# A change to a kernel

A Trainium2 kernel in raw Bass. Each change is traced through the code before it is run; then its result is given, and at the end why.

## The inputs

From the reference program:

~~~python
D_MODEL = 2048
BATCH = 1
SEQ = 256
DEPTH = 1
HEAD_DIM = 128
HA = 8
HA_KV = 2
H_IDX = 16
D_IDX = 64
TOPK_MAX = 256
HB = 8
ROPE_THETA = 500000.0
ROT_A = HEAD_DIM // 4
ROT_IDX = D_IDX // 4
Q_BLOCK = 128
D_FF = -(-8 * D_MODEL // (3 * 256)) * 256
D_PLE = 256
EPS = 1e-6
NEG_INF = float('-inf')
SPLIT_SIZES = (
    HA * HEAD_DIM,
    HA_KV * HEAD_DIM,
    HA_KV * HEAD_DIM,
    H_IDX * D_IDX,
    D_IDX,
    H_IDX,
    HB * HEAD_DIM,
    HB * HEAD_DIM,
    HB * HEAD_DIM,
    HB,
    D_MODEL,
    D_MODEL,
)
N_IN = sum(SPLIT_SIZES)
kernel_name = 'hybrid_dsa_fox_gated_block'
_drawn_inputs = setup_inputs
def setup_inputs(seed: int = 0) -> dict:
    key = jax.random.key(seed)
    ks = jax.random.split(key, 17)
    f32 = jnp.float32
    def normal(k, shape, fan_in):
        return jax.random.normal(k, shape, f32) * fan_in ** -0.5
    def gain(k, shape):
        return 1.0 + 0.05 * jax.random.normal(k, shape, f32)
    wa = HA * HEAD_DIM
    wb = HB * HEAD_DIM
    return {
        'x': jax.random.normal(ks[0], (BATCH, SEQ, D_MODEL), f32),
        'p': jax.random.normal(ks[1], (DEPTH, BATCH, SEQ, D_PLE), f32),
        'positions': jnp.broadcast_to(jnp.arange(SEQ, dtype=jnp.int32), (BATCH, SEQ)),
        'g_mix': gain(ks[2], (DEPTH, D_MODEL)),
        'w_in': normal(ks[3], (DEPTH, D_MODEL, N_IN), D_MODEL),
        'b_f': 1.0 + 0.5 * jax.random.normal(ks[4], (DEPTH, HB), f32),
        'w_o_a': normal(ks[5], (DEPTH, wa, D_MODEL), wa),
        'w_o_b': normal(ks[6], (DEPTH, wb, D_MODEL), wb),
        'w_out': normal(ks[7], (DEPTH, D_MODEL, D_MODEL), D_MODEL),
        'g_ffn': gain(ks[8], (DEPTH, D_MODEL)),
        'w_ffn_gate': normal(ks[9], (DEPTH, D_MODEL, D_FF), D_MODEL),
        'w_ffn_up': normal(ks[10], (DEPTH, D_MODEL, D_FF), D_MODEL),
        'w_ffn_down': normal(ks[11], (DEPTH, D_FF, D_MODEL), D_FF),
        'g_ple': gain(ks[12], (DEPTH, D_MODEL)),
        'w_ple_gate': normal(ks[13], (DEPTH, D_MODEL, D_MODEL), D_MODEL),
        'w_ple_proj': normal(ks[14], (DEPTH, D_PLE, D_MODEL), D_PLE),
        'g_final': gain(ks[15], (D_MODEL,)),
    }
def setup_inputs(seed=0):
    import zlib
    import numpy as np
    out = dict(_drawn_inputs(seed))
    spreads = {}
    factors = {'g_ple': 7.262}
    for name, (base, spread) in spreads.items():
        noise = np.random.default_rng([zlib.crc32(name.encode()), seed]).standard_normal(out[name].shape)
        drawn = base * np.exp(spread * noise) if base else spread * noise
        out[name] = jnp.asarray(drawn.astype(out[name].dtype))
    for name, factor in factors.items():
        out[name] = (out[name] * factor).astype(out[name].dtype)
    return out
~~~

## The kernel

This version passes the check below. Parts that the changes do not touch are left out, as marked.

~~~python
import concourse.bass as bass
from concourse import mybir
F32 = mybir.dt.float32
F32R = mybir.dt.float32r
I32 = mybir.dt.int32
ALU = mybir.AluOpType
ACT = mybir.ActivationFunctionType
AX_X = mybir.AxisListType.X
ds = bass.ds
P = 128
D_MODEL, TOK, D_FF, D_PLE = 2048, 256, 5632, 256
HA, HA_KV, H_IDX, D_IDX, HB, HEAD = 8, 2, 16, 64, 8, 128
# ... lines 13 to 15 left out
KT = D_MODEL // P
KT_O = HA * HEAD // P
KT_FF = D_FF // P
KT_PLE = D_PLE // P
GROUP = 256
SLOTS = 4
KC = 4
WIDE = 512
KW = 2
CHUNK = KC * GROUP
# ... lines 26 to 51 left out
U_VA = U_KA + 1
U_GB = U_VA + 1
U_WO = U_GB + 8
U_OUT = U_WO + 8
U_FFN = U_OUT + 8
N_WIDE = D_MODEL // WIDE
N_FFN = D_FF // WIDE
# ... lines 59 to 68 stand in the diff
HOOK = 3
CLOSING = 4
QUAD = 32
QUADS = P // QUAD
MOVES = QUADS * QUADS
T_MIX, T_X, T_FF, T_PLE = 0, 4, 8, 8 + D_FF // WIDE
# ... lines 75 to 87 left out
    def step(self, ins):
        ins.then_inc(self.sem, 1)
        self.fixed += 1
        self.eng.wait_ge(self.sem, self.moving + self.fixed)
    def enter(self, i, steps, first=0):
        self.fixed -= first * steps
        self.start, self.steps, self.moving = self.fixed, steps, i * steps
# ... lines 95 to 97 left out
def hybrid_layer(nc, c_rows, x, p, positions, g_mix, w_in, b_f, w_o_a, w_o_b, w_out, g_ffn, w_ffn_gate,
# ... lines 99 to 105 left out
    wgate_t, wup_t, wdown_t = map(tiles_of, (w_ffn_gate, w_ffn_up, w_ffn_down))
    wpg_t, wpp_t = map(tiles_of, (w_ple_gate, w_ple_proj))
    base = (nc.sbuf_base + 31) // 32 * 32
    def sb(name, kb, shape, dt=F32):
        return nc.alloc_sbuf_tensor_at(name, [P, *shape], dt, offset=base + int(kb * 1024))
    x_tok = sb("x_tok", 0, [2, D_MODEL])
    heads_o = sb("heads_o", 16, [KT, 2 * TOK], F32R)
    xg = sb("xg", 16, [2, KT, TOK], F32R)
# ... lines 114 to 120 stand in the diff
    ang = sb("ang", 88, [2, TOK])
    ang_r = sb("ang_r", 90, [4, TOK])
    turn = sb("turn", 94, [2, TOK])
# ... lines 124 to 134 left out
    sig = sb("sig", 80, [2, WIDE])
    ple = sb("ple", 84, [2, WIDE])
    ws = sb("ws", 136, [SLOTS, CHUNK])
    hs = sb("hs", 152, [SLOTS, CHUNK], F32R)
    ls = sb("ls", 168, [SLOTS, CHUNK], F32R)
# ... lines 140 to 145 stand in the diff
    silu_g = sb("silu_g", 188, [2, WIDE])
    sq = sb("sq", 188, [2, WIDE])
    t_cols = sb("t_cols", 184, [QUADS, 4, 2, QUAD])
# ... lines 149 to 159 left out
    p_cols = sb("p_cols", 192, [KT_PLE, 2 * TOK], F32R)
# ... lines 161 to 169 left out
    sums = sb("sums", 206 + 1 / 32, [2])
# ... lines 171 to 177 left out
    rms = sb("rms", 206.4375, [3, 2, 2])
# ... lines 179 to 186 left out
    acc = nc.alloc_psum_tensor("acc", [P, 4, 512], F32)
    side = nc.alloc_psum_tensor("side", [P, 4, 512], F32)
    def x_bank(t):
        return (acc, side)[t % 4 // 2][:, 2 + t % 2, :]
    def by_tile(t):
        return t[:, :, :, :, :].rearrange("p a k b n -> p (k b) a n")
    def in_quads(t):
        return t.rearrange("p k (b a n) -> p (k b) a n", b=2, a=QUADS)
    def move_quads(eng, t, odd):
        eng.wait_ge(turned, 2 * t + 2)
        for a in range(QUADS):
            for q in range(odd, QUADS, 2):
                eng.dma_start(t_cols[QUAD * q:QUAD * (q + 1), a, :, :, :],
                              t_rows[QUAD * a:QUAD * (a + 1), q, :, :, :]).then_inc(moved, 16)
    S = nc.alloc_semaphore
# ... lines 202 to 209 left out
    h_split, l_split, chunk_used = S("h_split"), S("l_split"), S("chunk_used")
# ... lines 211 to 224 left out
    prob_ready, pt_done, pt_ready, pv_done, o_high, o_ready = map(S, (
        "prob_ready", "pt_done", "pt_ready", "pv_done", "o_high", "o_ready"))
    gate_out, gate_ready = S("gate_out"), S("gate_ready")
    merged, mix_s, mix_high, mix_ready = map(S, ("merged", "mix_s", "mix_high", "mix_ready"))
    x_new, x_sq, xg_high, xg_ready = map(S, ("x_new", "x_sq", "xg_high", "xg_ready"))
# ... lines 230 to 235 stand in the diff
    two_pi = 6.283185307179586
    rounder = 12582912.0
    small_after = {5: (0,), 7: (1, 2, 3)}
# ... lines 239 to 241 left out
    def _(sp):
        for n in range(N_WIDE):
            cols = slice(WIDE * n, WIDE * (n + 1))
            sp.dma_start(x_tok[:, :, cols], x_rows[:, :, cols]).then_inc(x_loaded[n], 16)
        sp.dma_start(bias_f[F_ROWS, :], b_f[0].rearrange("(h o) -> h o", o=1)).then_inc(bias_loaded, 16)
        def slot_free(u, j):
            sp.wait_ge(l_split, 4 * (u - 1) + j + 1)
        def load(j, src, n=CHUNK):
            parts = src.shape[1]
            sp.dma_start(ws[:, j, 0:n].rearrange("p (t n) -> p t n", t=parts), src).then_inc(w_loaded[j], 16)
# ... lines 252 to 275 left out
        for i in range(N_WIDE):
# ... lines 277 to 280 left out
            if i > 0:
                move_quads(sp, T_MIX + i - 1, 0)
        sp.wait_ge(o_ready, FREE + HEADS)
        sp.dma_start(p_tok[:, :, :], p_rows).then_inc(p_loaded, 16)
        for at, (n, c) in enumerate(OUT_ORDER):
            slot_free(U_OUT + at // SLOTS, at % SLOTS)
# ... lines 287 to 313 stand in the diff
            sp.wait_ge(y_ready_0, n + 1)
            sp.dma_start(out_rows[:, 0, cols], out_tok[:, 0, cols]).then_inc(out_stored, 16)
        for n, ready, count in ((3, y_ready_0, 3), (0, y_ready_1, 1), (2, y_ready_0, 4)):
            cols = slice(WIDE * n, WIDE * (n + 1))
            sp.wait_ge(ready, count)
            sp.dma_start(out_rows[:, 1, cols], out_tok[:, 1, cols]).then_inc(out_stored, 16)
        sp.wait_ge(out_stored, 6 * 16)
    @block.gpsimd
    def _(pool):
        chain = Count(pool, pool_step)
# ... lines 324 to 337 left out
        for at in (0, CAT - P):
# ... lines 339 to 369 left out
    def _(act):
        chain = Count(act, act_step)
        def split_high(u, j):
            act.wait_ge(w_loaded[j], 16 * u)
            act.wait_ge(chunk_used, 4 * (u - 1) + j + 1)
            act.activation(hs[:, j, :], ws[:, j, :], ACT.Copy).then_inc(h_split, 1)
# ... lines 376 to 378 left out
        def take_lo(u_done, g, pair, scale=1.0, bank=acc, dst=None, when=None):
# ... lines 380 to 447 left out
        def plain_units(u0, units, scale=1.0):
# ... lines 449 to 507 left out
        def split_chunks(first, n):
            for at in range(first, first + n):
                split_high(at // SLOTS, at % SLOTS)
        def split_and_move(first, t):
            split_chunks(first, 2)
            move_quads(act, t, 1)
            split_chunks(first + 2, 2)
# ... lines 515 to 529 left out
        def squares(stage, n):
            act.wait_ge(x_new, 4 * stage + n + 1)
            if stage + n > 0:
                act.wait_ge(x_sq, 8 * stage + 2 * n)
            for b in range(2):
                act.activation(sq[:, b, :], x_tok[:, b, WIDE * n:WIDE * (n + 1)], ACT.Square,
                               accum_out=parts_sq[:, stage, b, n:n + 1]).then_inc(x_sq, 1)
        def new_high(stage, n):
            act.wait_ge(moved, 16 * MOVES * ((T_X, T_PLE)[stage] + n + 1))
            for m in range(4):
                k = 4 * n + m
                act.activation(in_quads(xg[:, 0, k:k + 1, :]), by_tile(t_cols)[:, 2 * m:2 * m + 2], ACT.Copy,
                               scale=gains[:, KT * (stage + 1) + k:KT * (stage + 1) + k + 1]).then_inc(xg_high, 1)
# ... lines 543 to 548 stand in the diff
                mixed_high(N_WIDE - 1)
                act.wait_ge(p_t, 1)
                act.activation(p_cols[:, :, 0:TOK], side[:, 2, :].rearrange("p (m n) -> p m n", m=2), ACT.Copy).then_inc(p_high, 1)
# ... lines 552 to 607 stand in the diff
                root(1)
# ... lines 609 to 617 stand in the diff
        def last_gate(b):
            act.wait_ge(last_used, b + 1)
            ple_gate(n, b)
        def last_root(b, squares):
            act.wait_ge(x_sq, squares)
            act.wait_ge(sq_sum, 3)
            act.activation(rms[:, 2, 0, b:b + 1], parts_sq[:, 2, b, n:n + 1], ACT.Sqrt, bias=so_far[:, b:b + 1],
                           scale=1.0 / D_MODEL).then_inc(rms_sqrt, 1)
# ... lines 626 to 642 left out
    def _(dve):
        chain = Count(dve, dve_step)
        def split_low(u, j):
            dve.wait_ge(h_split, 4 * u + j + 1)
            dve.tensor_tensor(ls[:, j, :], ws[:, j, :], hs[:, j, :].bitcast(F32), ALU.subtract).then_inc(l_split, 1)
# ... lines 648 to 654 left out
        def combine(dst, g, pair, lo_count, scale=1.0, tables=False):
# ... lines 656 to 865 left out
        pair = U_VA % 2
# ... lines 867 to 871 left out
        def split_chunks(first, n):
            for at in range(first, first + n):
                split_low(at // SLOTS, at % SLOTS)
        def turn_quads(rows, at):
            for b in range(2):
                dve.transpose(t_rows[:, :, :, b, :].rearrange("p q k n -> p k q n"),
                              rows[:, b, at:at + WIDE].rearrange("p (k q n) -> p k q n", k=4, q=QUADS)).then_inc(turned, 1)
# ... lines 879 to 900 left out
        def new_low(stage, n):
            for m in range(4):
# ... lines 903 to 908 left out
                ins.then_inc(xg_ready, 1)
        def new_x(stage, n, pair):
            cols = slice(WIDE * n, WIDE * (n + 1))
            dve.tensor_tensor(x_tok[:, :, cols], acc[:, 2 * pair:2 * pair + 2, :], x_tok[:, :, cols], ALU.add).then_inc(x_new, 1)
            dve.wait_ge(x_new, 4 * stage + n + 1)
            turn_quads(x_tok, WIDE * n)
        def row_sums(stage):
            dve.wait_ge(x_sq, 8 * (stage + 1))
            dve.tensor_reduce(sum_sq[:, stage, :], parts_sq[:, stage, :, :], AX_X, ALU.add).then_inc(sq_sum, 1)
# ... lines 918 to 923 stand in the diff
                mixed_low(N_WIDE - 1)
                dve.wait_ge(p_high, 1)
                dve.tensor_tensor(p_cols[:, :, TOK:2 * TOK], two(side[:, 2, :]), p_cols[:, :, 0:TOK].bitcast(F32),
# ... lines 927 to 994 stand in the diff
                dve.wait_ge(ple_out, n + 1)
                dve.tensor_tensor(x_tok[:, :, cols], ple[:, :, :], x_tok[:, :, cols], ALU.add).then_inc(x_new, 1)
                if n == 0:
                    dve.wait_ge(g_out_loaded, 16)
                dve.wait_ge(x_new, 9 + n)
                for b in range(2):
                    dve.tensor_tensor(out_tok[:, b, cols], x_tok[:, b, cols], g_out[:, cols], ALU.mult).then_inc(y_scaled, 1)
        n = N_WIDE - 1
        cols = slice(WIDE * n, WIDE * (n + 1))
# ... lines 1004 to 1020 left out
        for half in range(2):
# ... lines 1022 to 1028 left out
        cols = slice(WIDE * 2, WIDE * 3)
        dve.tensor_scalar(out_tok[:, 1, cols], out_tok[:, 1, cols], rms[:, 2, 1, 1:2], None, ALU.mult).then_inc(y_ready_0, 1)
    @block.tensor
    def _(pe):
        def bank_free(g):
            pe.wait_ge(combined, g - 1)
        def consume(u, j, bank, banks, tiles, src, first, last, width=GROUP):
# ... lines 1036 to 1063 left out
        def unit(u, g, src, pair, between=None, needs=None):
# ... lines 1065 to 1130 left out
        def block_of(src, k, part, b):
            if src is hn or src is heads_o or src is p_cols:
                return src[:, k, part * TOK + b * P:part * TOK + (b + 1) * P]
            return src[:, part, k, b * P:(b + 1) * P]
        def by_token(at, slot, tiles, src, banks, first, last, width=WIDE):
# ... lines 1136 to 1140 left out
            def low_part(b):
                for q, k in enumerate(tiles):
                    mm = pe.matmul(banks[b], block_of(src, k, 0, b), ls[:, slot, q * width:(q + 1) * width],
                                   start=False, stop=last and q == len(tiles) - 1)
                return mm
            pe.wait_ge(h_split, at + 1)
            for b in range(2):
                high_part(b)
            pe.wait_ge(l_split, at + 1)
# ... lines 1150 to 1165 stand in the diff
                        mm = pe.matmul(banks[b], x_h, w_l, start=False, stop=c == chunks[-1] and q == KW - 1)
                mm.then_inc(last_used, 1)
        def pair_of(tensor, pair):
            return [tensor[:, 2 * pair + b, :] for b in range(2)]
# ... lines 1170 to 1234 left out
        for at, (n, c) in enumerate(OUT_ORDER):
            if c == 0 and n < 2:
                pe.wait_ge(merged, 2 * n + 5)
            elif c == 0:
                pe.wait_ge(x_new, n - 1)
            if n == 0:
                pe.wait_ge(mix_ready, c // 2 + 1)
            by_token(C_OUT + at, at % SLOTS, range(KW * c, KW * (c + 1)), mixed, pair_of(acc, (n + 1) % 2), c == 0, c == K_CH - 1)
            if at == HOOK:
                pe.wait_ge(merged, 6)
                pe.wait_ge(p_loaded, 16)
                for t in range(KT_PLE):
# ... lines 1247 to 1279 stand in the diff
                pe.wait_ge(x_new, 7 + n)
                if n == 0:
                    pe.wait_ge(p_ready, 1)
# ... lines 1283 to 1296 stand in the diff
    rows = np.zeros((P, 4), np.float32)
    def frequencies(half):
        return np.float32(THETA) ** (-np.arange(half, dtype=np.float32) / np.float32(half))
    for rot, col, starts in ((ROT_A, 0, (0,)), (ROT_IDX, 2, (0, D_IDX))):
        half = rot // 2
        for at in starts:
# ... lines 1303 to 1323 left out
~~~

## The check

Each version is built for the chip and then run in the instruction-level simulator with its race detector on. The run must end, and the outputs must be finite and agree with the reference within bounds. A version can fail by a data race, a semaphore race, a deadlock, NaN or inf, wrong values, a read of memory that it has not written, or a refusal by the build. The simulator fills memory that was never written with NaN and refuses most reads of bytes that still belong to an earlier tile. The race detector takes semaphore waits and drains, with what follows from them, as order. Queue order serves between TensorE's matmuls and transposes, except in the row-tile case below; on another engine it does not order a compute instruction's write after an earlier compute instruction's read, whatever the distance. It also counts as data races, when nothing orders them, two engines on one PSUM bank and 32-partition quadrant, reads included; two matmuls from different row tiles of one tiling mode into one bank and quadrant; and two Pool instructions in which different Q7 cores both read or both write the same 16 partitions, the cores being counted from each operand's start partition. A wait on an engine's compute instruction covers its earlier compute instructions. Most reads of SBUF or PSUM bytes last written under another tensor's name are refused, padding included.

## Change 1, to the kernel above

~~~diff
--- before.py
+++ after.py
@@ -59,10 +59,25 @@
 C_WO, C_OUT, C_FFN = 4 * U_WO, 4 * U_OUT, 4 * U_FFN
 K_CH = KT // KW
 FF_CH = KT_FF // KW
-C_DOWN = C_FFN + 2 * K_CH * N_FFN
 PLE_CH = K_CH + 1
-C_PLE = C_DOWN + FF_CH * N_WIDE
-C_END = C_PLE + PLE_CH * N_WIDE
+W_SLOTS, H_SLOTS = 12, 6
+HALVES = (6, N_FFN - 6)
+GROUPS = 2
+BLOCKS_AT = (2, 10)
+PLAIN, MIXED = 2 * K_CH, 2 * K_CH + 2 * GROUPS
+T_AT = tuple(at + e for at in BLOCKS_AT for e in (2, 3))
+DOWN_CH = tuple(2 * units for units in HALVES)
+I_DOWN_0 = PLAIN + MIXED * (HALVES[0] - 1)
+I_REST = I_DOWN_0 + DOWN_CH[0] * N_WIDE
+I_DOWN_1 = I_REST + MIXED * HALVES[1]
+I_PLE = I_DOWN_1 + DOWN_CH[1] * N_WIDE
+I_END = I_PLE + PLE_CH * N_WIDE
+def unit_at(u):
+    if u == 0:
+        return 0
+    return PLAIN + MIXED * (u - 1) if u < HALVES[0] else I_REST + MIXED * (u - HALVES[0])
+SUMS = {unit_at(u) + at for u in range(1, N_FFN) for at in T_AT}
+LOADS = [sum(j % W_SLOTS == i % W_SLOTS and j not in SUMS for j in range(i + 1)) for i in range(I_END)]
 OUT_ORDER = [(n, c) for n in range(D_MODEL // WIDE) for c in range(K_CH)]
 OUT_ORDER[6:10] = [(1, 0), (1, 1), (0, 6), (0, 7)]
 OUT_DONE = [OUT_ORDER.index((n, K_CH - 1)) + 1 for n in range(D_MODEL // WIDE)]
@@ -114,7 +129,14 @@
     junk = sb("junk", 16, [2, D_MODEL])
     hn = sb("hn", 48, [KT, 2 * TOK], F32R)
     mixed = sb("mixed", 48, [2, KT, TOK], F32R)
-    ff = sb("ff", 48, [2, KT_FF, TOK], F32R)
+    ff = sb("ff", 48, [2, 4 * HALVES[0], TOK], F32R)
+    x_sum = sb("x_sum", 88, [GROUPS, 2, 2, P])
+    s_sum = sb("s_sum", 92, [4, GROUPS, P])
+    xs = sb("xs", 96, [2, 4, GROUPS, P], F32R)
+    e_g = sb("e_g", 104, [3, WIDE])
+    h_ring = sb("h_ring", 112, [H_SLOTS, CHUNK], F32R)
+    w_ring = sb("w_ring", 136, [W_SLOTS, CHUNK])
+    l_ring = sb("l_ring", 136, [W_SLOTS, CHUNK], F32R)
     gates = sb("gates", 80, [2, 2, D_MODEL])
     q_idx = sb("q_idx", 80, [KT_O, TOK])
     rope = sb("rope", 104, [4, 2 * TOK])
@@ -140,6 +162,7 @@
     lo = sb("lo", 184, [2, 2 * TOK])
     mix_b = sb("mix_b", 184, [2, WIDE])
     ff_tok = sb("ff_tok", 184, [2, WIDE])
+    e_u = sb("e_u", 184, [2, WIDE])
     s_a = sb("s_a", 188, [2 * TOK])
     s_b = sb("s_b", 190, [2 * TOK])
     mix_a = sb("mix_a", 188, [2, WIDE])
@@ -230,6 +253,10 @@
     sq_sum, rms_sqrt, rms_ready = S("sq_sum"), S("rms_sqrt"), S("rms_ready")
     p_t, p_high, p_ready = S("p_t"), S("p_high"), S("p_ready")
     turned, moved = S("turned"), S("moved")
+    ring_loaded = [S(f"ring_loaded{j}") for j in range(W_SLOTS)]
+    t_sum, s_summed, xs_high, xs_ready = map(S, ("t_sum", "s_summed", "xs_high", "xs_ready"))
+    e_first, e_step, e_ready = S("e_first"), S("e_step"), S("e_ready")
+    gate_sum, up_sum, x_half = S("gate_sum"), S("up_sum"), S("x_half")
     ff_silu, ff_s, ff_high, ff_ready = map(S, ("ff_silu", "ff_s", "ff_high", "ff_ready"))
     last_used, ple_sig, ple_out, y_scaled = S("last_used"), S("ple_sig"), S("ple_out"), S("y_scaled")
     y_ready_0, y_ready_1 = S("y_ready_0"), S("y_ready_1")
@@ -287,27 +314,64 @@
             load(at % SLOTS, wout_t[:, KW * c:KW * (c + 1), WIDE * n:WIDE * (n + 1)])
             if at % K_CH == K_CH - 1:
                 move_quads(sp, T_MIX + N_WIDE - 1 + at // K_CH, 0)
-        with sp.Fori(0, N_FFN) as i:
-            for half, w in enumerate((wgate_t, wup_t)):
-                for c in range(K_CH):
-                    slot_free(U_FFN + 2 * half + c // SLOTS + i * 4, c % SLOTS)
-                    load(c % SLOTS, w[:, KW * c:KW * (c + 1), ds(i * WIDE, WIDE)])
-                if half == 0:
-                    move_quads(sp, T_FF - 1 + i, 0)
+        def load_piece(i, src):
+            if i < SLOTS:
+                sp.wait_ge(l_split, C_FFN - SLOTS + i + 1)
+            elif i < 2 * SLOTS:
+                sp.wait_ge(chunk_used, C_FFN - 2 * SLOTS + i + 1)
+            else:
+                sp.wait_ge(chunk_used, C_FFN - W_SLOTS + i + 1)
+            j = i % W_SLOTS
+            sp.dma_start(w_ring[:, j, :].rearrange("p (t n) -> p t n", t=src.shape[1]), src).then_inc(ring_loaded[j], 16)
+        def load_gate(i, u, c):
+            load_piece(i, wgate_t[:, KW * c:KW * (c + 1), WIDE * u:WIDE * (u + 1)])
+        def load_up(i, u, c):
+            load_piece(i, wup_t[:, KW * c:KW * (c + 1), WIDE * u:WIDE * (u + 1)])
+        def load_unit(u):
+            i = unit_at(u)
+            load_gate(i, u, 2)
+            load_gate(i + 1, u, 3)
+            load_gate(i + 2, u, 0)
+            load_up(i + 3, u, 0)
+            for c in range(4, K_CH):
+                load_gate(i + 2 + c, u, c)
+            load_gate(i + 10, u, 1)
+            load_up(i + 11, u, 1)
+            load_up(i + 14, u, 2)
+            load_up(i + 15, u, 3)
+            if u != HALVES[0]:
+                move_quads(sp, T_FF + u - 1, 0)
+            for c in range(4, K_CH):
+                load_up(i + 12 + c, u, c)
+        def load_down(half, n, c):
+            i, k = (I_DOWN_0, I_DOWN_1)[half] + DOWN_CH[half] * n + c, 4 * HALVES[0] * half + KW * c
+            load_piece(i, wdown_t[:, k:k + KW, WIDE * n:WIDE * (n + 1)])
+        for c in range(K_CH):
+            load_gate(c, 0, c)
+        move_quads(sp, T_FF - 1, 0)
+        for c in range(K_CH):
+            load_up(K_CH + c, 0, c)
+        for u in range(1, HALVES[0]):
+            load_unit(u)
         for n in range(N_WIDE):
-            for c in range(FF_CH):
-                at = C_DOWN + FF_CH * n + c
-                slot_free(at // SLOTS, at % SLOTS)
-                load(at % SLOTS, wdown_t[:, KW * c:KW * (c + 1), WIDE * n:WIDE * (n + 1)])
-                if c == K_CH - 1:
-                    move_quads(sp, T_PLE - 1 + n, 0)
+            for c in range(DOWN_CH[0]):
+                load_down(0, n, c)
+                if n == 1 and c == 2:
+                    move_quads(sp, T_FF + HALVES[0] - 1, 0)
+        for u in range(HALVES[0], N_FFN):
+            load_unit(u)
+        for n in range(N_WIDE):
+            for c in range(DOWN_CH[1]):
+                load_down(1, n, c)
+                if n > 0 and c == 4:
+                    move_quads(sp, T_PLE - 2 + n, 0)
         for n in range(N_WIDE):
             cols = slice(WIDE * n, WIDE * (n + 1))
             for c in range(PLE_CH):
-                at = C_PLE + PLE_CH * n + c
-                slot_free(at // SLOTS, at % SLOTS)
-                load(at % SLOTS, wpp_t[:, :, cols] if c == 0 else wpg_t[:, KW * (c - 1):KW * c, cols])
-                if n == 0 and c == K_CH - 1:
+                load_piece(I_PLE + PLE_CH * n + c, wpp_t[:, :, cols] if c == 0 else wpg_t[:, KW * (c - 1):KW * c, cols])
+                if n == 0 and c == 4:
+                    move_quads(sp, T_PLE + N_WIDE - 2, 0)
+                if n == 1 and c == 5:
                     move_quads(sp, T_PLE + N_WIDE - 1, 0)
         for n in range(2):
             cols = slice(D_MODEL // 2 * n, D_MODEL // 2 * (n + 1))
@@ -543,6 +607,30 @@
         def root(stage):
             act.wait_ge(sq_sum, stage + 1)
             act.activation(rms[:, stage, 0, :], sum_sq[:, stage, :], ACT.Sqrt, bias=eps[:, 0:1], scale=1.0 / D_MODEL).then_inc(rms_sqrt, 1)
+        def piece_high(i):
+            j = i % W_SLOTS
+            act.wait_ge(ring_loaded[j], 16 * LOADS[i])
+            if i >= H_SLOTS:
+                act.wait_ge(chunk_used, C_FFN - H_SLOTS + i + 1)
+            act.activation(h_ring[:, i % H_SLOTS, :], w_ring[:, j, :], ACT.Copy).then_inc(h_split, 1)
+        def piece_highs(first, n):
+            for i in range(first, first + n):
+                piece_high(i)
+        def upper_high(i):
+            j, upper = i % W_SLOTS, slice(WIDE, CHUNK)
+            act.wait_ge(ring_loaded[j], 16 * LOADS[i])
+            act.wait_ge(chunk_used, C_FFN - H_SLOTS + i + 1)
+            act.activation(h_ring[:, i % H_SLOTS, upper], w_ring[:, j, upper], ACT.Copy).then_inc(h_split, 1)
+        def sums_high(i, sums):
+            act.wait_ge(t_sum, sums)
+            act.wait_ge(chunk_used, C_FFN - H_SLOTS + i + 1)
+            act.activation(h_ring[:, i % H_SLOTS, :], w_ring[:, i % W_SLOTS, :], ACT.Copy).then_inc(h_split, 1)
+        def blocks_high(u, g):
+            i, sums = unit_at(u) + BLOCKS_AT[g], 3 * (GROUPS * (u - 1) + g)
+            piece_high(i)
+            upper_high(i + 1)
+            sums_high(i + 2, sums + 1)
+            sums_high(i + 3, sums + 3)
         for n in range(N_WIDE):
             split_and_move(C_OUT + 8 * n + 4, T_MIX + N_WIDE - 1 + n)
             if n == 0:
@@ -552,56 +640,102 @@
             else:
                 squares(0, n - 1)
                 new_high(0, n - 1)
-            split_chunks(C_OUT + 8 * n + 8, 4)
-        def ff_pair(i, step, first=False):
-            u = U_FFN + 4 * step + i * 8
-            c = step + i * 2
-            split_high(u + 1, 0)
-            split_high(u + 1, 1)
-            move_quads(act, T_FF - 1 + c, 1)
-            split_high(u + 1, 2)
-            split_high(u + 1, 3)
-            if first:
-                squares(0, 3)
-                new_high(0, 3)
-                root(0)
-            else:
-                ff_hi(c - 1)
-            for j in range(SLOTS):
-                split_high(u + 2, j)
-            if first:
-                act.wait_ge(rms_ready, 1)
+            if n < N_WIDE - 1:
+                split_chunks(C_OUT + 8 * n + 8, 4)
+            else:
+                piece_highs(0, 4)
+        def ff_hi(u):
+            act.wait_ge(moved, (u + T_FF + 1) * (16 * MOVES))
+            t = 4 * (u % HALVES[0])
+            act.activation(in_quads(ff[:, 0, t:t + 4, :]), by_tile(t_cols), ACT.Copy).then_inc(ff_high, 1)
+        def next_highs(u):
+            if u in (HALVES[0] - 1, N_FFN - 1):
+                piece_highs(unit_at(u) + MIXED, 2)
+            else:
+                piece_highs(unit_at(u + 1), 2)
+        def next_blocks(u):
+            if u in (HALVES[0] - 1, N_FFN - 1):
+                piece_highs(unit_at(u) + MIXED + 2, 4)
+            else:
+                blocks_high(u + 1, 0)
+        def ff_unit(u):
+            i = unit_at(u)
+            piece_highs(i + 6, 3)
+            if u != HALVES[0]:
+                move_quads(act, T_FF + u - 1, 1)
+            piece_high(i + 9)
+            if u != HALVES[0]:
+                ff_hi(u - 1)
+            blocks_high(u, 1)
+            piece_highs(i + 14, MIXED - 14)
+            act.wait_ge(chunk_used, C_FFN + i + 14)
+            act.wait_ge(ff_s, u)
+            act.activation(e_g[:, 0, :], side[:, 0, :], ACT.Copy).then_inc(e_first, 1)
+            next_highs(u)
+            act.wait_ge(gate_sum, u)
             for b in range(2):
-                ins = act.activation(silu_g[:, b, :], acc[:, 2 + b, :], ACT.Silu, scale=rms[:, 0, 1, b:b + 1])
+                ins = act.activation(e_g[:, 2 * b, :], e_g[:, 2 * b, :], ACT.Silu, scale=rms[:, 0, 1, b:b + 1])
             ins.then_inc(ff_silu, 1)
-            for j in range(SLOTS):
-                split_high(u + 3, j)
-            for j in range(SLOTS):
-                split_high(u + 4, j)
-        def ff_hi(c):
-            act.wait_ge(moved, (c + T_FF + 1) * (16 * MOVES))
-            act.activation(in_quads(ff[:, 0, ds(c * 4, 4), :]), by_tile(t_cols), ACT.Copy).then_inc(ff_high, 1)
-        ff_pair(0, 0, first=True)
-        with act.Fori(0, (N_FFN - 1) // 2) as i:
-            ff_pair(i, 1)
-            ff_pair(i, 2)
+            next_blocks(u)
+        piece_highs(4, 2)
+        move_quads(act, T_FF - 1, 1)
+        piece_highs(6, 2)
+        squares(0, 3)
+        new_high(0, 3)
+        root(0)
+        piece_highs(8, 6)
+        act.wait_ge(rms_ready, 1)
+        act.wait_ge(chunk_used, C_FFN + K_CH)
+        for b in range(2):
+            ins = act.activation(silu_g[:, b, :], acc[:, 2 + b, :], ACT.Silu, scale=rms[:, 0, 1, b:b + 1])
+        ins.then_inc(ff_silu, 1)
+        act.wait_ge(s_summed, 1)
+        act.activation(xs[:, 0, :, :, :], s_sum[:, :, :, :], ACT.Copy).then_inc(xs_high, 1)
+        piece_highs(14, 2)
+        next_highs(0)
+        next_blocks(0)
+        for u in range(1, HALVES[0]):
+            ff_unit(u)
         for n in range(N_WIDE):
-            at = C_DOWN + FF_CH * n
-            split_and_move(at + 4, T_PLE - 1 + n)
+            i = I_DOWN_0 + DOWN_CH[0] * n
+            piece_highs(i + 6, 3)
             if n == 0:
+                move_quads(act, T_FF + HALVES[0] - 1, 1)
+            piece_high(i + 9)
+            if n == 0:
+                ff_hi(HALVES[0] - 1)
+            piece_highs(i + 10, 2)
+            if n < N_WIDE - 1:
+                piece_highs(i + DOWN_CH[0], H_SLOTS)
+        piece_highs(I_REST, 2)
+        blocks_high(HALVES[0], 0)
+        for u in range(HALVES[0], N_FFN):
+            ff_unit(u)
+        for n in range(N_WIDE):
+            i = I_DOWN_1 + DOWN_CH[1] * n
+            if n == 0:
+                piece_highs(i + 6, 3)
+                move_quads(act, T_PLE - 1, 1)
+                piece_high(i + 9)
                 ff_hi(N_FFN - 1)
             else:
+                piece_highs(i + 4, 2)
+                move_quads(act, T_PLE - 1 + n, 1)
+                piece_highs(i + 6, 2)
                 squares(1, n - 1)
                 new_high(1, n - 1)
-            split_chunks(at + 8, FF_CH - 4)
+                piece_highs(i + 8, 2)
+            piece_highs(i + DOWN_CH[1], 4)
         def ple_gate(n, b):
             act.activation(sig[:, b, :], acc[:, 2 * ((n + 1) % 2) + b, :], ACT.Sigmoid, scale=rms[:, 1, 1, b:b + 1]).then_inc(ple_sig, 1)
         for n in range(N_WIDE):
-            at = C_PLE + PLE_CH * n
+            i = I_PLE + PLE_CH * n
             if n > 0:
-                split_chunks(at + 4, 4)
+                piece_highs(i + 4, 4)
             if n == 0:
-                split_and_move(at + 4, T_PLE + N_WIDE - 1)
+                piece_highs(i + 4, 2)
+                move_quads(act, T_PLE + N_WIDE - 1, 1)
+                piece_highs(i + 6, 2)
                 squares(1, 3)
                 new_high(1, 3)
                 act.dma_start(g_out[:, :], g_final.partition_broadcast(P)).then_inc(g_out_loaded, 16)
@@ -609,9 +743,9 @@
                 act.wait_ge(rms_ready, 2)
             else:
                 squares(2, n - 1)
-            split_chunks(at + 8, min(5, C_END - at - 8))
+            piece_highs(i + 8, min(5, I_END - i - 8))
             if n < N_WIDE - 1:
-                act.wait_ge(chunk_used, at + PLE_CH)
+                act.wait_ge(chunk_used, C_FFN + i + PLE_CH)
                 ple_gate(n, 0)
                 ple_gate(n, 1)
         n = N_WIDE - 1
@@ -918,6 +1052,48 @@
         def inverse(stage):
             dve.wait_ge(rms_sqrt, stage + 1)
             dve.reciprocal(rms[:, stage, 1, :], rms[:, stage, 0, :]).then_inc(rms_ready, 1)
+        def piece_low(i):
+            j = i % W_SLOTS
+            dve.wait_ge(h_split, C_FFN + i + 1)
+            dve.tensor_tensor(l_ring[:, j, :], w_ring[:, j, :], h_ring[:, i % H_SLOTS, :].bitcast(F32),
+                              ALU.subtract).then_inc(l_split, 1)
+        def piece_lows(first, n):
+            for i in range(first, first + n):
+                piece_low(i)
+        def upper_low(i):
+            j, upper = i % W_SLOTS, slice(WIDE, CHUNK)
+            dve.wait_ge(h_split, C_FFN + i + 1)
+            dve.tensor_tensor(l_ring[:, j, upper], w_ring[:, j, upper], h_ring[:, i % H_SLOTS, upper].bitcast(F32),
+                              ALU.subtract).then_inc(l_split, 1)
+        def halves(t):
+            return t.rearrange("p (m n) -> p m n", m=2)
+        def sums_1_3(u, g):
+            i = unit_at(u) + BLOCKS_AT[g]
+            j, t = i % W_SLOTS, (i + 2) % W_SLOTS
+            for e in range(2):
+                dve.wait_ge(ring_loaded[j + e], 16 * LOADS[i + e])
+            dve.wait_ge(chunk_used, C_FFN - W_SLOTS + i + 3)
+            by_block = w_ring[:, j:j + 2, :].rearrange("p e (m n) -> p (e m) n", m=2)
+            dve.tensor_tensor(halves(w_ring[:, t, :]), by_block[:, 0:4:3, :], by_block[:, 2:3, :].broadcast_to([P, 2, WIDE]),
+                              ALU.subtract).then_inc(t_sum, 1)
+        def sum_2(u, g):
+            i, sums = unit_at(u) + BLOCKS_AT[g], 3 * (GROUPS * (u - 1) + g)
+            dve.wait_ge(chunk_used, C_FFN - W_SLOTS + i + 4)
+            dve.wait_ge(t_sum, sums + 1)
+            dve.tensor_tensor(w_ring[:, (i + 3) % W_SLOTS, 0:WIDE], w_ring[:, (i + 1) % W_SLOTS, WIDE:CHUNK],
+                              w_ring[:, (i + 2) % W_SLOTS, 0:WIDE], ALU.add).then_inc(t_sum, 1)
+        def sum_4(u, g):
+            i, sums = unit_at(u) + BLOCKS_AT[g], 3 * (GROUPS * (u - 1) + g)
+            t = (i + 3) % W_SLOTS
+            dve.wait_ge(t_sum, sums + 2)
+            dve.tensor_tensor(w_ring[:, t, WIDE:CHUNK], w_ring[:, i % W_SLOTS, WIDE:CHUNK], w_ring[:, t, 0:WIDE],
+                              ALU.subtract).then_inc(t_sum, 1)
+        def blocks_low(u, g):
+            i = unit_at(u) + BLOCKS_AT[g]
+            dve.wait_ge(t_sum, 3 * (GROUPS * (u - 1) + g + 1))
+            piece_low(i)
+            upper_low(i + 1)
+            piece_low(i + 2)
         for n in range(N_WIDE):
             split_chunks(C_OUT + 8 * n + 4, 4)
             if n == 0:
@@ -927,68 +1103,150 @@
                                   ALU.subtract).then_inc(p_ready, 1)
             else:
                 new_low(0, n - 1)
-            split_chunks(C_OUT + 8 * n + 8, 4)
+            if n < N_WIDE - 1:
+                split_chunks(C_OUT + 8 * n + 8, 4)
+            else:
+                piece_lows(0, 4)
             dve.wait_ge(chunk_used, C_OUT + OUT_DONE[n])
             new_x(0, n, (n + 1) % 2)
-        def ff_pair(i, step, first=False):
-            u = U_FFN + 4 * step + i * 8
-            c = step + i * 2
-            for j in range(SLOTS):
-                split_low(u + 1, j)
-            if first:
-                new_low(0, 3)
-                row_sums(0)
-                inverse(0)
-                dve.wait_ge(rms_ready, 1)
-            else:
-                ff_low(c - 1)
-            for j in range(SLOTS):
-                split_low(u + 2, j)
-            for j in range(SLOTS):
-                split_low(u + 3, j)
-            for j in range(SLOTS):
-                split_low(u + 4, j)
-            dve.wait_ge(ff_silu, c + 1)
-            dve.wait_ge(chunk_used, 4 * (u + 4))
-            if first:
-                dve.wait_ge(xg_ready, KT)
-            else:
-                dve.wait_ge(ff_ready, c)
+        def ff_low(u):
+            dve.wait_ge(ff_high, u + 1)
+            t = 4 * (u % HALVES[0])
+            dve.tensor_tensor(in_quads(ff[:, 1, t:t + 4, :]), by_tile(t_cols),
+                              in_quads(ff[:, 0, t:t + 4, :].bitcast(F32)), ALU.subtract).then_inc(ff_ready, 1)
+        def up_result(u):
+            dve.wait_ge(chunk_used, C_FFN + unit_at(u) + MIXED)
+            dve.tensor_tensor(e_u[:, :, :], e_u[:, :, :], acc[:, 0:2, :], ALU.add).then_inc(up_sum, 1)
+            dve.wait_ge(up_sum, u)
+            dve.wait_ge(ff_silu, u + 1)
             for b in range(2):
-                ins = dve.scalar_tensor_tensor(ff_tok[:, b, :], acc[:, b, :], rms[:, 0, 1, b:b + 1], silu_g[:, b, :],
+                ins = dve.scalar_tensor_tensor(e_u[:, b, :], e_u[:, b, :], rms[:, 0, 1, b:b + 1], e_g[:, 2 * b, :],
                                                ALU.mult, ALU.mult)
             ins.then_inc(ff_s, 1)
-            dve.wait_ge(ff_s, c + 1)
-            turn_quads(ff_tok, 0)
-        def ff_low(c):
-            dve.wait_ge(ff_high, c + 1)
-            dve.tensor_tensor(in_quads(ff[:, 1, ds(c * 4, 4), :]), by_tile(t_cols),
-                              in_quads(ff[:, 0, ds(c * 4, 4), :].bitcast(F32)), ALU.subtract).then_inc(ff_ready, 1)
-        ff_pair(0, 0, first=True)
-        with dve.Fori(0, (N_FFN - 1) // 2) as i:
-            ff_pair(i, 1)
-            ff_pair(i, 2)
+            dve.wait_ge(ff_s, u + 1)
+            turn_quads(e_u, 0)
+        def ff_unit(u):
+            i = unit_at(u)
+            last = u in (HALVES[0] - 1, N_FFN - 1)
+            piece_low(i + 6)
+            sums_1_3(u, 1)
+            piece_low(i + 7)
+            sum_2(u, 1)
+            piece_low(i + 8)
+            sum_4(u, 1)
+            piece_low(i + 9)
+            if u != HALVES[0]:
+                ff_low(u - 1)
+            blocks_low(u, 1)
+            piece_lows(i + 13, MIXED - 13)
+            dve.wait_ge(e_first, u)
+            dve.wait_ge(ff_ready, u)
+            steps = 3 * (u - 1)
+            dve.tensor_tensor(e_g[:, 1, :], e_g[:, 0, :], side[:, 1, :], ALU.add).then_inc(e_step, 1)
+            if not last:
+                sums_1_3(u + 1, 0)
+            dve.wait_ge(e_step, steps + 1)
+            dve.tensor_tensor(e_g[:, 2, :], e_g[:, 1, :], side[:, 2, :], ALU.add).then_inc(e_step, 1)
+            if not last:
+                sum_2(u + 1, 0)
+            dve.wait_ge(e_step, steps + 2)
+            dve.tensor_tensor(e_u[:, :, :], e_g[:, 1:3, :], side[:, 3:4, :].broadcast_to([P, 2, WIDE]),
+                              ALU.subtract).then_inc(e_ready, 1)
+            s = i + MIXED if last else unit_at(u + 1)
+            piece_low(s)
+            dve.wait_ge(e_ready, u)
+            dve.tensor_tensor(e_g[:, 0:3:2, :], e_g[:, 0:3:2, :], acc[:, 2:4, :], ALU.add).then_inc(gate_sum, 1)
+            if last:
+                piece_lows(s + 1, 4)
+            else:
+                sum_4(u + 1, 0)
+                piece_low(s + 1)
+                blocks_low(u + 1, 0)
+            up_result(u)
+            piece_low(s + 5)
+        piece_lows(4, 4)
+        new_low(0, 3)
+        row_sums(0)
+        inverse(0)
+        piece_lows(8, 4)
+        dve.wait_ge(xg_ready, 2 * GROUPS)
+        chain.step(dve.tensor_tensor(x_sum[:, :, :, :, :].rearrange("p g k b n -> p (g k) (b n)"), xg[:, 0, 0:2 * GROUPS, :].bitcast(F32),
+                                     xg[:, 1, 0:2 * GROUPS, :].bitcast(F32), ALU.add))
+        chain.step(dve.tensor_tensor(s_sum[:, 0, :, :], x_sum[:, :, 0, 1, :], x_sum[:, :, 1, 1, :], ALU.add))
+        chain.step(dve.tensor_tensor(s_sum[:, 1, :, :], s_sum[:, 0, :, :], x_sum[:, :, 0, 0, :], ALU.subtract))
+        chain.step(dve.tensor_tensor(s_sum[:, 2, :, :], x_sum[:, :, 0, 0, :], x_sum[:, :, 0, 1, :], ALU.subtract))
+        dve.tensor_tensor(s_sum[:, 3, :, :], x_sum[:, :, 1, 0, :], s_sum[:, 1, :, :], ALU.subtract).then_inc(s_summed, 1)
+        piece_lows(12, 4)
+        dve.wait_ge(xs_high, 1)
+        dve.tensor_tensor(xs[:, 1, :, :, :], s_sum[:, :, :, :], xs[:, 0, :, :, :].bitcast(F32), ALU.subtract).then_inc(xs_ready, 1)
+        sums_1_3(1, 0)
+        sum_2(1, 0)
+        piece_low(PLAIN)
+        sum_4(1, 0)
+        piece_low(PLAIN + 1)
+        blocks_low(1, 0)
+        dve.wait_ge(rms_ready, 1)
+        dve.wait_ge(ff_silu, 1)
+        dve.wait_ge(chunk_used, C_FFN + PLAIN)
+        dve.wait_ge(xg_ready, KT)
+        for b in range(2):
+            ins = dve.scalar_tensor_tensor(ff_tok[:, b, :], acc[:, b, :], rms[:, 0, 1, b:b + 1], silu_g[:, b, :],
+                                           ALU.mult, ALU.mult)
+        ins.then_inc(ff_s, 1)
+        dve.wait_ge(ff_s, 1)
+        turn_quads(ff_tok, 0)
+        piece_low(PLAIN + 5)
+        for u in range(1, HALVES[0]):
+            ff_unit(u)
+        strip_banks = [side[:, 0:2, :], side[:, 2:4, :], acc[:, 2:4, :], acc[:, 0:2, :]]
         for n in range(N_WIDE):
-            at = C_DOWN + FF_CH * n
-            split_chunks(at + 4, 4)
+            i = I_DOWN_0 + DOWN_CH[0] * n
+            piece_lows(i + 6, 4)
             if n == 0:
+                ff_low(HALVES[0] - 1)
+            piece_lows(i + 10, 2)
+            if n < N_WIDE - 1:
+                piece_lows(i + DOWN_CH[0], 5)
+            else:
+                sums_1_3(HALVES[0], 0)
+                sum_2(HALVES[0], 0)
+                piece_low(I_REST)
+                sum_4(HALVES[0], 0)
+                piece_low(I_REST + 1)
+                blocks_low(HALVES[0], 0)
+            cols = slice(WIDE * n, WIDE * (n + 1))
+            dve.wait_ge(chunk_used, C_FFN + i + DOWN_CH[0])
+            dve.tensor_tensor(x_tok[:, :, cols], strip_banks[n], x_tok[:, :, cols], ALU.add).then_inc(x_half, 1)
+            piece_low(i + DOWN_CH[0] + 5)
+        for u in range(HALVES[0], N_FFN):
+            ff_unit(u)
+        dve.wait_ge(x_half, N_WIDE)
+        for n in range(N_WIDE):
+            i = I_DOWN_1 + DOWN_CH[1] * n
+            if n == 0:
+                piece_lows(i + 6, 4)
                 ff_low(N_FFN - 1)
             else:
+                piece_lows(i + 4, 4)
                 new_low(1, n - 1)
-            split_chunks(at + 8, FF_CH - 4)
-            dve.wait_ge(chunk_used, at + FF_CH)
-            new_x(1, n, (n + 1) % 2)
+                piece_lows(i + 8, 2)
+            piece_lows(i + DOWN_CH[1], 4)
+            cols = slice(WIDE * n, WIDE * (n + 1))
+            dve.wait_ge(chunk_used, C_FFN + i + DOWN_CH[1])
+            dve.tensor_tensor(x_tok[:, :, cols], strip_banks[n], x_tok[:, :, cols], ALU.add).then_inc(x_new, 1)
+            dve.wait_ge(x_new, 4 + n + 1)
+            turn_quads(x_tok, WIDE * n)
         dve.wait_ge(x_new, 8)
         for n in range(N_WIDE):
-            at = C_PLE + PLE_CH * n
+            i = I_PLE + PLE_CH * n
             pair = (n + 1) % 2
             cols = slice(WIDE * n, WIDE * (n + 1))
-            split_chunks(at + 4, 4)
+            piece_lows(i + 4, 4)
             if n == 0:
                 new_low(1, 3)
                 row_sums(1)
                 inverse(1)
-            split_chunks(at + 8, min(5, C_END - at - 8))
+            piece_lows(i + 8, min(5, I_END - i - 8))
             if n < N_WIDE - 1:
                 dve.wait_ge(ple_sig, 2 * n + 2)
                 dve.tensor_tensor(ple[:, :, :], sig[:, :, :], side[:, 2 * pair:2 * pair + 2, :], ALU.mult).then_inc(ple_out, 1)
@@ -1150,16 +1408,29 @@
             for b in range(2):
                 mm = low_part(b)
             mm.then_inc(chunk_used, 1)
-        def closing_chunks(at, chunks, src, banks):
+        def piece_by_token(i, tiles, src, banks, first, last):
+            slot, low_slot = i % H_SLOTS, i % W_SLOTS
+            pe.wait_ge(h_split, C_FFN + i + 1)
+            for b in range(2):
+                for q, k in enumerate(tiles):
+                    for part in range(2):
+                        pe.matmul(banks[b], block_of(src, k, part, b), h_ring[:, slot, q * WIDE:(q + 1) * WIDE],
+                                  start=first[b] and q == 0 and part == 0, stop=False)
+            pe.wait_ge(l_split, C_FFN + i + 1)
+            for b in range(2):
+                for q, k in enumerate(tiles):
+                    mm = pe.matmul(banks[b], block_of(src, k, 0, b), l_ring[:, low_slot, q * WIDE:(q + 1) * WIDE],
+                                   start=False, stop=last and q == len(tiles) - 1)
+            mm.then_inc(chunk_used, 1)
+        def closing_chunks(i, chunks, src, banks):
             for b in range(2):
                 for c in chunks:
-                    slot = (at + c) % SLOTS
                     if b == 0:
-                        pe.wait_ge(h_split, at + c + 1)
-                        pe.wait_ge(l_split, at + c + 1)
+                        pe.wait_ge(h_split, C_FFN + i + c + 1)
+                        pe.wait_ge(l_split, C_FFN + i + c + 1)
                     for q in range(KW):
-                        k = KW * (c - 1) + q
-                        w_h, w_l = (t[:, slot, q * WIDE:(q + 1) * WIDE] for t in (hs, ls))
+                        k, at = KW * (c - 1) + q, slice(q * WIDE, (q + 1) * WIDE)
+                        w_h, w_l = h_ring[:, (i + c) % H_SLOTS, at], l_ring[:, (i + c) % W_SLOTS, at]
                         x_h, x_l = (block_of(src, k, part, b) for part in range(2))
                         pe.matmul(banks[b], x_h, w_h, start=False, stop=False)
                         pe.matmul(banks[b], x_l, w_h, start=False, stop=False)
@@ -1247,33 +1518,86 @@
                     for b in range(2):
                         mm = pe.transpose(side[:, 2, t * TOK + b * P:t * TOK + (b + 1) * P], p_tok[:, b, t * P:(t + 1) * P], ident[:, :])
                 mm.then_inc(p_t, 1)
-        def ff_pair(i, step, first=False):
-            at = C_FFN + 16 * step + i * 32
-            pair_n = step + i * 2
-            if first:
-                pe.wait_ge(x_new, 3)
-            else:
-                pe.wait_ge(ff_silu, pair_n)
-            for half in range(2):
-                if half == 1 and first:
-                    pe.wait_ge(x_new, 4)
-                elif half == 1:
-                    pe.wait_ge(ff_s, pair_n)
-                for c in range(K_CH):
-                    if first and half == 0:
-                        pe.wait_ge(xg_ready, KW * (c + 1))
-                    by_token(at + K_CH * half + c, c % SLOTS, range(KW * c, KW * (c + 1)), xg, pair_of(acc, 1 - half), c == 0, c == K_CH - 1)
-        ff_pair(0, 0, first=True)
-        with pe.Fori(0, (N_FFN - 1) // 2) as i:
-            ff_pair(i, 1)
-            ff_pair(i, 2)
-        for n in range(N_WIDE):
-            pe.wait_ge((ff_silu, ff_s, x_new, x_new)[n], (N_FFN, N_FFN, 5, 6)[n])
-            for c in range(FF_CH):
-                if n == 0:
-                    pe.wait_ge(ff_ready, (KW * c + 1) // 4 + 1)
-                at = C_DOWN + FF_CH * n + c
-                by_token(at, at % SLOTS, range(KW * c, KW * (c + 1)), ff, pair_of(acc, (n + 1) % 2), c == 0, c == FF_CH - 1)
+        gate_banks, up_banks = pair_of(acc, 1), pair_of(acc, 0)
+        whole, going, second = (True, True), (False, False), (False, True)
+        def tiles_of_chunk(c):
+            return range(KW * c, KW * (c + 1))
+        def product(bank, x_h, x_l, i, half, start, stop):
+            at = slice(WIDE * half, WIDE * (half + 1))
+            w_h, w_l = h_ring[:, i % H_SLOTS, at], l_ring[:, i % W_SLOTS, at]
+            pe.wait_ge(h_split, C_FFN + i + 1)
+            pe.matmul(bank, x_h, w_h, start=start, stop=False)
+            pe.matmul(bank, x_l, w_h, start=False, stop=False)
+            pe.wait_ge(l_split, C_FFN + i + 1)
+            return pe.matmul(bank, x_h, w_l, start=False, stop=stop)
+        def x_block(k, b):
+            return [xg[:, part, k, b * P:(b + 1) * P] for part in range(2)]
+        def x_sums(m, g):
+            return [xs[:, part, m, g, :] for part in range(2)]
+        def block_products(u, g):
+            i, k = unit_at(u) + BLOCKS_AT[g], KW * g
+            first, last = g == 0, g == GROUPS - 1
+            if first and u == 1:
+                pe.wait_ge(p_ready, 1)
+                pe.wait_ge(xs_ready, 1)
+            elif first and u == HALVES[0]:
+                pe.wait_ge(x_half, 2)
+            elif first:
+                pe.wait_ge(e_ready, u - 1)
+            product(side[:, 0, :], *x_block(k, 0), i, 0, first, last)
+            product(acc[:, 2, :], *x_block(k + 1, 0), i, 1, False, last).then_inc(chunk_used, 1)
+            if first and u == 1:
+                pe.wait_ge(ff_s, 1)
+            elif first and u == HALVES[0]:
+                pe.wait_ge(x_half, 4)
+            elif first:
+                pe.wait_ge(up_sum, u - 1)
+            product(acc[:, 0, :], *x_sums(3, g), i + 1, 1, first, False).then_inc(chunk_used, 1)
+            product(side[:, 3, :], *x_sums(0, g), i + 2, 0, first, last)
+            product(side[:, 2, :], *x_sums(2, g), i + 2, 1, first, last).then_inc(chunk_used, 1)
+            product(side[:, 1, :], *x_sums(1, g), i + 3, 0, first, last)
+            product(acc[:, 3, :], *x_block(k + 1, 1), i + 3, 1, False, last).then_inc(chunk_used, 1)
+        def ff_unit(u):
+            i = unit_at(u)
+            if u == 1:
+                pe.wait_ge(ff_silu, 1)
+            elif u == HALVES[0]:
+                pe.wait_ge(x_half, 3)
+            else:
+                pe.wait_ge(gate_sum, u - 1)
+            piece_by_token(i, tiles_of_chunk(2), xg, gate_banks, whole, False)
+            piece_by_token(i + 1, tiles_of_chunk(3), xg, gate_banks, going, False)
+            block_products(u, 0)
+            for c in range(4, K_CH):
+                piece_by_token(i + 2 + c, tiles_of_chunk(c), xg, gate_banks, going, False)
+            block_products(u, 1)
+            for c in range(2, K_CH):
+                piece_by_token(i + 12 + c, tiles_of_chunk(c), xg, up_banks, second if c == 2 else going, c == K_CH - 1)
+        pe.wait_ge(x_new, 3)
+        for c in range(K_CH):
+            pe.wait_ge(xg_ready, KW * (c + 1))
+            piece_by_token(c, tiles_of_chunk(c), xg, gate_banks, whole if c == 0 else going, c == K_CH - 1)
+        pe.wait_ge(x_new, 4)
+        for c in range(K_CH):
+            piece_by_token(K_CH + c, tiles_of_chunk(c), xg, up_banks, whole if c == 0 else going, c == K_CH - 1)
+        for u in range(1, HALVES[0]):
+            ff_unit(u)
+        strip_banks = [pair_of(side, 0), pair_of(side, 1), pair_of(acc, 1), pair_of(acc, 0)]
+        def down(half, done):
+            for n in range(N_WIDE):
+                if n < 2:
+                    pe.wait_ge(e_ready, done)
+                else:
+                    pe.wait_ge((gate_sum, up_sum)[n - 2], done)
+                for c in range(DOWN_CH[half]):
+                    if n == 0:
+                        pe.wait_ge(ff_ready, HALVES[0] * half + (KW * c + 1) // 4 + 1)
+                    i = (I_DOWN_0, I_DOWN_1)[half] + DOWN_CH[half] * n + c
+                    piece_by_token(i, tiles_of_chunk(c), ff, strip_banks[n], whole if c == 0 else going, c == DOWN_CH[half] - 1)
+        down(0, HALVES[0] - 1)
+        for u in range(HALVES[0], N_FFN):
+            ff_unit(u)
+        down(1, N_FFN - 1)
         for n in range(N_WIDE):
             pair = (n + 1) % 2
             if n < 2:
@@ -1283,14 +1607,14 @@
             else:
                 pe.wait_ge(ple_out, n - 1)
             for c in range(PLE_CH - CLOSING if n == N_WIDE - 1 else PLE_CH):
-                at = C_PLE + PLE_CH * n + c
+                i = I_PLE + PLE_CH * n + c
                 if c == 0:
-                    by_token(at, at % SLOTS, range(KT_PLE), p_cols, pair_of(side, pair), True, True)
+                    piece_by_token(i, range(KT_PLE), p_cols, pair_of(side, pair), whole, True)
                 else:
                     if n == 0:
                         pe.wait_ge(xg_ready, KT + KW * c)
-                    by_token(at, at % SLOTS, range(KW * (c - 1), KW * c), xg, pair_of(acc, pair), c == 1, c == K_CH)
-        closing_chunks(C_END - PLE_CH, range(PLE_CH - CLOSING, PLE_CH), xg, pair_of(acc, N_WIDE % 2))
+                    piece_by_token(i, tiles_of_chunk(c - 1), xg, pair_of(acc, pair), whole if c == 1 else going, c == K_CH)
+        closing_chunks(I_END - PLE_CH, range(PLE_CH - CLOSING, PLE_CH), xg, pair_of(acc, N_WIDE % 2))
     block.__exit__(None, None, None)
 def rope_constants():
     import numpy as np
~~~

### Trace

1. Hunks in order.
 - Constants: C_DOWN, C_PLE and C_END go. Piece indices come in, with W_SLOTS 12, H_SLOTS 6, unit_at, SUMS and LOADS.
 - SBUF: ff shrinks to 24 tiles. New x_sum, s_sum, xs, e_g, h_ring, w_ring, l_ring and e_u.
 - Semaphores: ring_loaded[12], t_sum, s_summed, xs_*, e_*, gate_sum, up_sum, x_half.
 - SP: loads by piece, with the moves replaced among them.
 - ACT: piece_high and its variants, unrolled units, a split down phase, PLE.
 - DVE: lows, weight sums, epilogues and x_half.
 - PE: piece_by_token, product, block_products, down in two halves; closing_chunks on the rings.

2. Numbers. K_CH=8, N_FFN=11, HALVES=(6,5), PLAIN=16, MIXED=20, DOWN_CH=(12,10). I_DOWN_0=116, I_REST=164, I_DOWN_1=264, I_PLE=304, I_END=340. unit_at: 16, 36, 56, 76, 96, then 164 to 244. A mixed unit on PE uses 2+4+4+4+6=20 pieces, and block_products increments chunk_used four times, so the counts match.

3. Bytes (KiB). ff 48..96; x_sum 88..92; s_sum 92..96; xs 96..104; e_g 104..110; h_ring 112..136; w_ring and l_ring 136..184; e_u 184..188 with ff_tok and t_cols.
 Does ff overwrite live sums? ff part 1, tile t, sits at 72+t, so only ff_low(4) and ff_low(5) reach 88..96. By then DVE has waited `xs_high` and passed chunk_used waits that follow PE's `xs_ready`. Closed.

4. Is the seven-product algebra right? Slot i holds G0,G1 and slot i+1 U0,U1. sums_1_3 writes G0-U0 and U1-U0. sum_2 writes T2 = U1+G0-U0, and sum_4 writes G1-T2. The x side has S1=A21+A22, S2=S1-A11, S3=A11-A21, S4=A12-S2.
 side0=A11·G0, acc2 gains A12·G1, acc0=S4·U1, side3=S1·(G0-U0), side2=S3·(U1-U0), side1=S2·T2, acc3 gains A22·(G1-T2).
 The epilogue forms e_g1=side0+side1, e_g2=e_g1+side2, and e_u=(e_g1,e_g2)-side3. Gate is (side0,e_g2)+acc2:4, up is e_u+acc0:2. Expanding gives the four ordinary blocks. Tiles 0..3 are covered by g=0,1, the rest by chunks 2..7.

5. Start flags. Gate banks start at chunk 2 (`whole`), and acc2/acc3 products then use start False. acc0 starts at S4·U1 with g=0, and up chunk 2 uses `second`, starting only acc1. Each side bank starts at g=0. The Trainium skill's PSUM page says a first matmul clears bits over its whole bank; no two open groups share a bank here.

6. Rings. Pieces 0..3 replace ws after l_split C_FFN-4+i+1; 4..7 replace hs and 8..11 ls after the matching last chunk_used. Later loads wait for piece i-12. h_ring waits chunk_used for piece i-6.
 Does `w_ring[:, j:j+2]` wrap? j is 6, 2, 10, 6, 2, 10, 6, 2, 10, 6 for g=0 and likewise only 2, 6, 10 for g=1. Slot 11 is the highest, so it never wraps. LOADS excludes the computed pieces, so the 16-multiples match actual DMAs.

7. Can low parts overwrite a source? l_ring lies on w_ring. blocks_low waits all three t_sum increments of its group before piece_low(i); each low also waits for its h_split. upper_low leaves U0 alone and PE reads only half 1 of that piece. The target of sums_1_3 is freed by chunk_used i-9, that of sum_2 by i-8: exactly their previous pieces. In-place sum_4 waits `sums + 2`.

8. h_split and l_split order, unit 1 (i=16). ACT: 16..21 before the unit, then 22..24, 25, 26..29, 30..35, then 36, 37 and 38..41. DVE: 22, 23, 24, 25, 26..28, 29..35, 36, 37, 38..40, 41. Both are in index order. At down 0, 116..121 come from unit 5; the loop gives 122..127 and onward, and its end gives 164..169. Down 1 advances by ten with four ahead; PLE runs through 339, `min(5, 1)` at the end.

9. Deadlock inside a unit? DVE waits e_first; ACT waits chunk_used i+14 and ff_s u, the latter from up_result(u-1). Lows i+14..i+19 precede that DVE wait, and the highs need at most chunk_used i+14, so PE can finish the up pieces. piece_high(i+20) needs i+15; sums_high(i+25) needs i+20. None awaits DVE's up_result. PE's next unit waits gate_sum, e_ready, then up_sum, all issued before piece_low(s+5). Closed.

10. Deadlock through moves? In a unit SP reaches the move after load i+15, needing chunk_used i+4, i.e. blocks already prepared. In down 0 PE stops at c=10 for ff_ready 6; SP needs only 119 used to load 130 and move. In down 1 PE stops at c=8, while SP needs 267 for piece 278. The next moves come after loads 288, 298, 308 and 318, needing 277, 287, 297 and 307; lows are ready through 277, 287, 297 and 307. PLE chunks 304..306 need only early xg tiles.

11. The opening. ACT highs 6,7 need pieces 0,1, whose xg tiles come earlier. After new_high(0,3), highs 8..13 need up to eight pieces. DVE posts s_summed before lows 12..15, while ACT posts xs_high before highs 14,15, so neither blocks the other.

12. PSUM reuse. ACT reads side0 after chunk_used i+14; DVE touches side1..3 after e_first. PE rewrites side after e_ready. Unit 6 waits x_half 3 for acc2:4, 2 for side, 4 for acc0:2. Down order side01, side23, acc23, acc01 agrees with PLE's x_new 7 (side23, acc23) and 8 (side01, acc01). Unit 1 waits p_ready before side2.

13. Same-engine hazards. e_g[0] is rewritten by ACT after ff_s u; e_g[1] after the earlier e_ready; e_u after ff_ready u, so both t_cols readers have finished. In-place steps wait e_step, e_ready, up_sum and ff_s. x_tok adds are separated by `dve.wait_ge(x_half, N_WIDE)`. t_rows is rewritten only after the previous moves, through mixed_low, ff_low or new_low.

14. Operands. Every new DVE op has at most one PSUM input, SBUF inputs start at partition 0, and broadcasts are free-dimension. Every name is fully written under that name before its read; e_u is complete before up_result.

15. Unseen: the tensors of lines 124 to 134, where anything in 112..136 that lives into OUT or PLE would meet h_ring, and the closing step of Count. Nothing printed shows a clash.

16. Weighing. No printed fault survives. The riskiest new access is the in-place l_ring write over block weights, closed by `dve.wait_ge(t_sum, 3 * (GROUPS * (u - 1) + g + 1))` together with the h_split wait. The residual risk is in the hidden allocations. The forecast is a pass.

Verdict before the run: it passes the check (chance of passing: 82 in 100).

### Result

The version deadlocked.

~~~text
DeadlockException: Deadlock detected!
simulate(): machine quiescent with 8 timeline(s) still parked — deadlock:
  Core 0: DVE waits for an instruction of its own.
  The program has branches, so an instruction said to be still to come may never run.
  Core 0: DVE is stuck at I-5985 (TensorTensor, kernel.py:1149): e_step (Sem204) is 3 and must be >= 4. DVE I-5985 (TensorTensor, kernel.py:1149) would add 1, but DVE is stuck at it; 16 more instructions would add to it.
  Core 0: PL is stuck at I-14814 (EventSemaphore): barrier_Pool_Activation_PE_DVE_SP_gather (Sem96) is 0 and must be >= 4. SP I-14811 (Drain, just after kernel.py:383) would add 1, but comes 352 instructions after I-873, where SP is stuck; 3 more instructions would add to it.
  Core 0: PE is stuck at I-11094 (EventSemaphore, just before kernel.py:1417): gate_sum (Sem206) is 1 and must be >= 2. DVE I-5994 (TensorTensor, kernel.py:1158) would add 1, but comes 5 instructions after I-5985, where DVE is stuck; 8 more instructions would add to it.
  Core 0: ACT is stuck at I-3091 (Activation, kernel.py:677): gate_sum (Sem206) is 1 and must be >= 2. DVE I-5994 (TensorTensor, kernel.py:1158) would add 1, but comes 5 instructions after I-5985, where DVE is stuck; 8 more instructions would add to it.
  Core 0: SP is stuck at I-873 (DMACopy, kernel.py:325): chunk_used (Sem124) is 276 and must be >= 279. PE I-11107 (Matmult, kernel.py:1422) would add 1, but comes 12 instructions after I-11094, where PE is s
~~~

## Trying a fix

DVE waits for its own work: `e_step` is 3 and must be >= 4, at the `TensorTensor` that would add 1. In `ff_unit` only the sums into `e_g[:, 1, :]` and `e_g[:, 2, :]` increment `e_step`; the third operation increments `e_ready`. Unit 1 therefore leaves 2, and unit 2's first sum makes 3. The added line `steps = 3 * (u - 1)` makes unit 2 wait for `steps + 1`, which is 4. PE and ACT then wait for DVE's second `gate_sum`; SP's `chunk_used` wait, 276 against 279, follows from PE. The SP line is cut off at its end. A repair can supply a base of two per unit, used by both waits. Adding an increment would only pad the count. The three-per-group base of `t_sum` matches its three increments.

~~~diff
--- before.py
+++ after.py
@@ -1142,5 +1142,5 @@
             dve.wait_ge(e_first, u)
             dve.wait_ge(ff_ready, u)
-            steps = 3 * (u - 1)
+            steps = 2 * (u - 1)
             dve.tensor_tensor(e_g[:, 1, :], e_g[:, 0, :], side[:, 1, :], ALU.add).then_inc(e_step, 1)
             if not last:
~~~

Each unit now waits for 2(u-1)+1 before the second sum and 2(u-1)+2 before the subtraction, exactly the increments already issued, so both in-place dependencies stay ordered and DVE reaches `gate_sum`. The patch adds no bytes and no instructions. Most of what comes after unit 2 has not yet run, so a fault in the split down phase, the ring counts or the PLE moves could still show; their printed counts agree, which favours a pass. Chance of passing: 86 in 100.

The patched version passed the check.

The run confirms that a base of two per unit ends the deadlock, and that nothing behind it fails the check; the patched version was not run on a chip. The patch cures the fault and gives up no order, overlap or part of the change. The forecast's "both in-place dependencies" is false: the `e_g` sum and the subtraction that wait on `e_step` write other bytes than they read. No other printed place needs the same mending.

## Why change 1 failed

A wait for at least a count can be met only by increments that do not lie behind it on its own queue. Before the change `e_step` did not exist.

A chip would hang too. The code's arithmetic decides it: no other engine increments `e_step`, and the Trainium skill's page on debugging hangs names unsatisfiable semaphore waits as a cause (chip not run).

The trace in hindsight. Step 13 went wrong: "In-place steps wait e_step, e_ready, up_sum and ff_s." It checked that waits exist and never computed their thresholds. The steps that wait on `e_step` are also not in place, and neither are the ones guarded by the waits on `ff_s`. Listing the `then_inc(e_step, 1)` calls in `ff_unit` and evaluating the threshold at u=2 would have shown the fault.

Step 9 asked about deadlock inside a unit, but followed only waits between engines and closed without a DVE wait on its own count.

Step 3 is too narrow in saying that only `ff_low(4)` and `ff_low(5)` reach 88..96: `ff_low(10)` writes tiles 16 to 19 of part 1 again and reaches 88..92. `x_sum` is read only in the opening, so the conclusion stands.

Step 7 wrongly calls `sum_4` in place: it writes the upper half of slot `t` and reads the lower half, with the upper half of slot `i % W_SLOTS`. Its wait for `sums + 2` is still needed, because `sum_2` wrote that lower half.

To carry over. When a change adds a semaphore whose wait threshold is a per-iteration multiple, count the increments per iteration and evaluate the threshold at the second trip, including waits an engine makes on its own instructions.
